# A change to a kernel

A Trainium2 kernel in raw Bass. Each change is traced through the code before it is run; then its result is given, and at the end why.

## The inputs

From the reference program:

~~~python
D_MODEL = 1024
BATCH = 1
SEQ = 512
DEPTH = 2
GRID_W = 64
CTX_LEN = 256
N_MIXERS = 2
N_FNET_LAYERS = (DEPTH + 1) // 2
N_RWKV_LAYERS = DEPTH // 2
N_VRES_LAYERS = N_RWKV_LAYERS - 1
FNET_GROUPS = 4
FNET_GROUP_DIM = D_MODEL // FNET_GROUPS
HEAD_SIZE = 64
N_HEADS = D_MODEL // HEAD_SIZE
D_DECAY_LORA = 64
D_AAA_LORA = 64
D_MV_LORA = 32
D_GATE_LORA = 128
N_DIRS = 2
N_EXPERTS = 16
D_EXPERT = 1024
CAPACITY_FACTOR = 2
NORM_EPS = 1e-6
LNX_EPS = 64e-5
CHUNK = 128
D_MIX = D_MODEL
GMLP_HEADS = 4
GMLP_HEAD_DIM = 64
GMLP_W = GMLP_HEADS * GMLP_HEAD_DIM
SSD_HEADS = 6
SSD_HEAD_DIM = 64
SSD_W = SSD_HEADS * SSD_HEAD_DIM
SSD_GROUPS = 2
SSD_STATE = 64
SSD_CONV = 4
SSD_XBC = SSD_W + 2 * SSD_GROUPS * SSD_STATE
MLA_HEADS = 6
MLA_NOPE = 64
MLA_ROPE = 32
MLA_V = 64
MLA_W = MLA_HEADS * MLA_V
MLA_Q_RANK = 384
MLA_KV_RANK = 256
ROPE_BASE = 10000.0
D_FF = 4 * D_MODEL
EPS = 1e-6
IN_WIDTHS = (2 * GMLP_W, SSD_W, SSD_XBC, SSD_HEADS, MLA_Q_RANK, MLA_KV_RANK, MLA_ROPE)
def setup_inputs(seed=0):
    out = dict(first_inputs(seed))
    for name, value in second_inputs(seed + 1).items():
        if name != "x":
            out[name + "_2"] = value
    return out
def setup_inputs(seed=0):
    import zlib
    import numpy as np
    out = dict(_drawn_inputs(seed))
    spreads = {}
    factors = {'ada_b': 3.055,
     'fnet_bo': 8.0,
     'rw_w1': 3.51,
     'rw_w2': 3.481,
     'rw_lnx_b': 8.0,
     'gmlp_v_norm_g_2': 8.0,
     'gmlp_b_s_2': 8.0,
     'ssd_conv_b_2': 2.832,
     'ssd_norm_g_2': 4.084,
     'mla_q_norm_g_2': 8.0,
     'mla_kv_norm_g_2': 8.0,
     'final_norm_g_2': 2.816}
    for name, (base, spread) in spreads.items():
        noise = np.random.default_rng([zlib.crc32(name.encode()), seed]).standard_normal(out[name].shape)
        drawn = base * np.exp(spread * noise) if base else spread * noise
        out[name] = __import__('jax').numpy.asarray(drawn.astype(out[name].dtype))
    for name, factor in factors.items():
        out[name] = (out[name] * factor).astype(out[name].dtype)
    return out
~~~

## The kernel

This version passes the check below. Parts that the changes do not touch are left out, as marked.

~~~python
import math
from contextlib import ExitStack
import numpy as np
import concourse.bass as bass
from concourse import mybir
F32 = mybir.dt.float32
F32R = mybir.dt.float32r
ALU = mybir.AluOpType
ACT = mybir.ActivationFunctionType
AX = mybir.AxisListType.X
P = 128
D = 1024
KT = D // P
TX, TC = 512, 256
TA = TX + TC
# ... lines 16 to 29 left out
    off, at = 0, {}
# ... lines 31 to 35 left out
        at[name] = off
# ... lines 37 to 39 left out
def weight_plan(a):
    plan = []
    def cols(name, src, width=256):
        n = src.shape[1]
        for i, c in enumerate(range(0, n, width)):
            plan.append((f"{name}.{i}", src[:, c:min(n, c + width)]))
    def ada(i):
        cols(f"ada{i}", a["ada_w"][i])
    def moe(i):
        plan.append((f"router{i}", a["moe_router"][i]))
        def part(nm, e):
            for r in range(2):
                for n in range(2):
                    plan.append((f"w{nm}{i}.{e}.{r}.{n}",
# ... lines 54 to 61 left out
    plan.append(("dftC", a["dftC"]))
    plan.append(("dftTc", a["dftTc"]))
    plan.append(("dftT.0", a["dftT"][:, 0:TX]))
    plan.append(("dftT.1", a["dftT"][:, TX:2 * TX]))
    cols("fwo", a["fnet_wo"][0])
    moe(0)
    ada(1)
    plan.append(("w1", a["w1cat"]))
    plan.append(("w2", a["w2cat"]))
    plan.append(("a1", a["a1cat"]))
    plan.append(("a2", a["a2cat"]))
    cols("wk", a["rw_wk"][0])
    cols("wv", a["rw_wv"][0])
    cols("wr", a["rw_wr"][0])
    plan.append(("g1", a["rw_g1"][0]))
    plan.append(("g2", a["rw_g2"][0]))
    for n in range(5):
        plan.append((f"hold.{n}", None))
    cols("wo", a["rw_wo"][0])
    moe(1)
    for l in range(2):
        w = a["w_in_2"][l]
# ... lines 84 to 95 stand in the diff
        for half in range(2):
            for i in range(8 * half, 8 * half + 8):
                plan.append((f"i{l}.m1.{i}", a["mlp_w1_2"][l, :, 256 * i:256 * i + 256]))
            for n in range(2):
                for r in range(4 * half, 4 * half + 4):
                    plan.append((f"i{l}.m2.{n}.{r}",
                                 a["mlp_w2_2"][l, 512 * r:512 * r + 512, 512 * n:512 * n + 512]))
    return plan
def build(nc, a, out, table):
    marks = {}
    ctx = ExitStack()
    with ctx:
        def sb(name, shape):
            return ctx.enter_context(nc.sbuf_tensor(name, shape, F32))
        def semaphore(name):
# ... lines 111 to 116 left out
        H, H_r = both("H", [P, KT, TA])
# ... lines 118 to 129 left out
        SCRW = 22900
        scr, scr_r = both("scr", [P, SCRW])
        ps = ctx.enter_context(nc.psum_tensor("ps", [P, 8, 512], F32))
        dram = {s: nc.dram_tensor(f"st_{s}", (P, KT, TA), F32).ap() for s in STREAMS}
        def S(off, *dims, of=scr):
            n = int(np.prod(dims))
            assert off + n <= SCRW, (off, dims)
            t = of[:, off:off + n]
            if len(dims) == 2:
                return t.rearrange("p (a b) -> p a b", b=dims[1])
            if len(dims) == 3:
                return t.rearrange("p (a b c) -> p a b c", b=dims[1], c=dims[2])
            if len(dims) == 4:
                return t.rearrange("p (a b c d) -> p a b c d", b=dims[1], c=dims[2], d=dims[3])
            return t
        sems = {
            "T": semaphore("tensor_done"), "V": semaphore("vector_done"),
            "A": semaphore("scalar_done"), "G": semaphore("pool_done"),
            "const": semaphore("constants_loaded"), "out": semaphore("output_stored"),
        }
        for i in range(NSLOT):
            sems[f"slot{i}"] = semaphore(f"weight_slot_{i}_loaded")
        for i in range(5):
            sems[f"st{i}"] = semaphore(f"stage_tile_{i}_stored_by_pool")
            sems[f"sa{i}"] = semaphore(f"stage_tile_{i}_stored_by_scalar")
        for i in range(2):
            sems[f"ld{i}"] = semaphore(f"chunk_buffer_{i}_loaded")
        sems["aux"] = semaphore("stage_constants_loaded")
        tensor_done, vector_done, scalar_done, pool_done = (sems[e] for e in "TVAG")
        inputs_in, constants_in, output_out = sems["const"], sems["aux"], sems["out"]
        count = dict.fromkeys(sems, 0)
        waited = {}
        def did(e, ins, name=None, by=1):
            count[e] += by
            if name is not None:
                assert name not in marks, name
                marks[name] = (e, count[e])
        def at(step):
            e, v = table.get(step, ("T", 1)) if not table else table[step]
            return sems[e], v
        def later(eng, step):
            e, v = table.get(step, ("T", 1)) if not table else table[step]
            fresh = waited.get((eng.engine, e), 0) < v
            if fresh:
                waited[eng.engine, e] = v
            return fresh
        def own(eng, e):
            waited[eng.engine, e] = count[e]
            return sems[e], count[e]
# ... lines 179 to 186 left out
        def bank(pe, key):
            b = nbank[0] % 8
            nbank[0] += 1
            if owner[b] is not None:
                if later(pe, "free." + owner[b]):
                    pe.wait_ge(*at("free." + owner[b]))
            owner[b] = key
            marks["bank." + key] = ("bank", b)
            return ps[:, b, :]
        def tile(eng, key):
            if later(eng, key):
                eng.wait_ge(*at(key))
            return ps[:, table["bank." + key][1] if table else 0, :]
        plan = weight_plan(a)
        place = {name: (i % NSLOT, src.shape if src is not None else None) for i, (name, src) in enumerate(plan)}
        def weight(pe, name, of=ring):
            if later(pe, "w." + name):
                pe.wait_ge(*at("w." + name))
            s, (rows, cols) = place[name]
            n = max(1, rows // P)
            return of[0:min(P, rows), s, 0:n * cols].rearrange("p (k c) -> p k c", c=cols)
        block = ctx.enter_context(nc.Block())
        @block.sync
        def _(sp):
            def load(dst, src, name):
                did("const", sp.dma_start(dst, src).then_inc(inputs_in, 16), by=16)
# ... lines 213 to 220 left out
            for i, (name, src) in enumerate(plan):
# ... lines 222 to 225 left out
                if i >= NSLOT:
                    if later(sp, "wf." + plan[i - NSLOT][0]):
                        sp.wait_ge(*at("wf." + plan[i - NSLOT][0]))
                rows, cols = src.shape
                n = max(1, rows // P)
                dst = ring[0:min(P, rows), i % NSLOT, 0:n * cols].rearrange("p (k c) -> p k c", c=cols)
                did(f"slot{i % NSLOT}", sp.dma_start(dst, src.rearrange("(k p) c -> p k c", p=min(P, rows))).then_inc(sems[f"slot{i % NSLOT}"], 16), "w." + name, by=16)
            if later(sp, "final"):
                sp.wait_ge(*at("final"))
            did("out", sp.dma_start(out.rearrange("(k p) t -> p k t", p=P), H[:, :, 0:TX]).then_inc(output_out, 16), by=16)
            sp.wait_ge(sems["out"], 16)
        V, A_, T_, G_ = "V", "A", "T", "G"
# ... lines 238 to 241 left out
        def residual_scalar(act, tag, segs, norm, tiles=range(KT)):
            w = sum(s[1] for s in segs)
            for m in tiles if norm in EARLY else ():
                if later(act, f"{tag}.x{m}"):
                    act.wait_ge(*at(f"{tag}.x{m}"))
                did(A_, act.activation(H[:, m, 0:w], X[:, m, 0:w], ACT.Square).then_inc(scalar_done, 1), f"{norm}.sq{m}")
        def norm_sum(dve, norm, k, w):
# ... lines 249 to 252 left out
            did(V, dve.tensor_tensor(H[:, 0, 0:w], H[:, 0, 0:w], H[:, k, 0:w], ALU.add).then_inc(vector_done, 1))
# ... lines 254 to 256 left out
        def norm_scalar(act, tag, segs, n, shift):
            w = sum(s[1] for s in segs)
            rs = small_rs
            for k in range(KT) if tag not in EARLY else ():
                did(A_, act.activation(H[:, k, 0:w], X[:, k, 0:w], ACT.Square).then_inc(scalar_done, 1), f"{tag}.sq{k}")
            for s0, sn in segs:
                t = tile(act, f"{tag}.ss{s0}")
                did(A_, act.activation(rs[:, s0:s0 + sn], t[:, 0:sn], ACT.Sqrt, bias=eps[:, 0:1], scale=1.0 / D).then_inc(scalar_done, 1), f"free.{tag}.ss{s0}")
# ... lines 265 to 272 left out
        def norm_tensor(pe, tag, segs):
            if later(pe, f"{tag}.sum"):
                pe.wait_ge(*at(f"{tag}.sum"))
            for s0, sn in segs:
                b = bank(pe, f"{tag}.ss{s0}")
                did(T_, pe.matmul(b[:, 0:sn], ones[:, :], H[:, 0, s0:s0 + sn], start=True, stop=True).then_inc(tensor_done, 1), f"{tag}.ss{s0}")
# ... lines 279 to 324 left out
        def ada_vector(dve, i):
# ... lines 326 to 335 left out
            for n in range(2):
                sc = ada[:, 24 * n + 8:24 * n + 16, :]
                g = vec[:, VEC["norm_g"] + 16 * i + 8 * n:VEC["norm_g"] + 16 * i + 8 * n + 8]
                did(V, dve.scalar_tensor_tensor(gsc[:, n, :, :], sc, 1.0,
                                                g.unsqueeze(2).to_broadcast([P, KT, 2]), ALU.add, ALU.mult).then_inc(vector_done, 1), f"gsc{i}.{n}")
            dve.wait_ge(*own(dve, V))
        def part(dve, i, n):
            t = tile(dve, f"ada{i}.{n}")
            o = VEC["ada_b"] + 48 * i + 12 * n
            did(V, dve.tensor_tensor(ada[:, 12 * n:12 * n + 12, :], t[:, 0:24].rearrange("p (m c) -> p m c", c=2),
                                     vec[:, o:o + 12].unsqueeze(2).to_broadcast([P, 12, 2]), ALU.add).then_inc(vector_done, 1), f"free.ada{i}.{n}")
# ... lines 347 to 404 left out
        def fnet_scalar(act):
            for tt in range(6):
                for g in range(1, 4, 2):
                    t = tile(act, f"f1.{tt}.{g}")
                    did(A_, act.activation(Z[:, tt, g, :], t, ACT.Copy).then_inc(scalar_done, 1), f"free.f1.{tt}.{g}")
        def fnet_vector(dve):
# ... lines 411 to 414 left out
            for s0, sn in (SEGS[1], SEGS[0]):
                for d in range(KT):
                    t = tile(dve, f"f2.{d}.{s0}")
                    did(V, dve.tensor_copy(H[:, d, s0:s0 + sn], t[:, 0:sn]).then_inc(vector_done, 1), f"free.f2.{d}.{s0}")
# ... lines 419 to 421 left out
            for k in range(KT):
                for i, (s0, sn) in enumerate(SEGS):
                    did(V, dve.tensor_scalar(X[:, k, s0:s0 + sn], X[:, k, s0:s0 + sn], fb[:, k, i:i + 1], None, ALU.add).then_inc(vector_done, 1))
# ... lines 425 to 1043 left out
        def rows(q):
            return slice(64 * q, 64 * q + 64)
# ... lines 1046 to 1078 left out
        def wkv_scalar(act):
# ... lines 1080 to 1090 left out
            did("sa0", act.dma_start(MD[:, :, :], a["md"].rearrange("p (d c) -> p d c", d=2)).then_inc(sems["sa0"], 16), by=16)
            did("sa0", act.dma_start(LM[:, :, :], a["lm"].rearrange("p (d c) -> p d c", d=2)).then_inc(sems["sa0"], 16), "wkvc", by=16)
            for u, d, c, img, first in steps[0]:
                for n, s in chunk_streams(d, False):
                    did(f"sa{1 + d}", act.dma_start(LD[:, d, n, :].rearrange("p (k t) -> p k t", t=CH),
                                                dram[s][:, :, c * CH:c * CH + CH]).then_inc(sems[f"sa{1 + d}"], 16), by=16)
# ... lines 1097 to 1099 left out
            for n, pair in enumerate(steps):
                for u, d, c, img, first in pair:
                    for q in range(2):
                        t = tile(act, f"T{u}.{q}")
                        did(A_, act.activation(odd(BKT[d], q), t.rearrange("p (h c) -> p h c", c=CH), ACT.Copy).then_inc(scalar_done, 1), f"free.T{u}.{q}")
                for l in range(1, LEVELS):
                    for u, d, c, img, first in pair:
                        for g in range(2):
                            t = tile(act, f"G{u}.{l}.{g}")
                            did(A_, act.activation(GT[d][:, 4 * g:4 * g + 4, :], pairs(t), ACT.Copy).then_inc(scalar_done, 1), f"free.G{u}.{l}.{g}")
                    if n + 1 < len(steps) and l >= 4:
                        exps(*steps[n + 1][l - 4])
                for u, d, c, img, first in pair:
                    for g in range(2):
                        t = tile(act, f"Q{u}.{g}")
                        did(A_, act.activation(QB[d][:, 4 * g:4 * g + 4, :], pairs(t), ACT.Copy).then_inc(scalar_done, 1), f"free.Q{u}.{g}")
                for u, d, c, img, first in pair:
                    for g in range(2):
                        t = pairs(tile(act, f"S{u}.{g}"))
                        for q in range(2):
                            did(A_, act.activation(odd(SV[d][rows(1 - q), 8 * g:8 * g + 8, :], q), t[rows(1 - q)], ACT.Copy).then_inc(scalar_done, 1))
                        marks[f"free.S{u}.{g}"] = (A_, count[A_])
        def wkv_vector(dve):
# ... lines 1123 to 1131 left out
            def scan(u, d, c, img, first):
# ... lines 1133 to 1136 left out
                did(V, dve.tensor_tensor_scan(cs, RST, lw, 0.0, ALU.mult, ALU.add).then_inc(vector_done, 1))
                dve.wait_ge(*own(dve, V))
                did(V, dve.tensor_tensor(EM, CS, ld[:, 4, :], ALU.subtract).then_inc(vector_done, 1), f"cs{u}")
            def tildes(u, d, c, img, first):
# ... lines 1141 to 1150 left out
                for q in range(2):
                    did(V, dve.tensor_tensor(b[rows(q), :, 1 - q, :], v3(ld[rows(q), 3, :]), v3(EN[rows(q)]), ALU.mult).then_inc(vector_done, 1))
                    did(V, dve.tensor_tensor(b[rows(q), :, q, :], v3(ld[rows(q), 0, :]), v3(EN[rows(q)]), ALU.mult).then_inc(vector_done, 1))
# ... lines 1154 to 1160 left out
            for n, pair in enumerate(steps):
# ... lines 1162 to 1169 left out
                for u, d, c, img, first in pair:
                    if later(dve, f"nm{u}.0"):
                        dve.wait_ge(*at(f"nm{u}.0"))
                    did(V, dve.tensor_tensor(XI[d][:, :, :], NM[d][0], idb, ALU.add).then_inc(vector_done, 1), f"xi{u}.0.0")
# ... lines 1174 to 1177 left out
                for u, d, c, img, first in pair:
                    for g in range(2):
                        t = tile(dve, f"V{u}.{g}")[0:64, :].rearrange("p (j q c) -> p j q c", q=2, c=CH)
                        for q in range(2):
                            did(V, dve.tensor_copy(odd(SV[d][rows(q), 8 * g:8 * g + 8, :], q), t[:, :, q, :]).then_inc(vector_done, 1))
                        marks[f"free.V{u}.{g}"] = (V, count[V])
                for l in range(1, LEVELS):
                    for u, d, c, img, first in pair:
                        for g in range(2):
                            t = pairs(tile(dve, f"P{u}.{l}.{g}"))
                            x = XI[d][:, 4 * g:4 * g + 4, :]
                            did(V, dve.tensor_tensor(x, t, x, ALU.add).then_inc(vector_done, 1), f"xi{u}.{l}.{g}")
# ... lines 1190 to 1207 left out
                for u, d, c, img, first in pair:
                    for g in range(2):
                        t = pairs(tile(dve, f"Z{u}.{g}"))
                        z = ZS[d][:, 4 * g:4 * g + 4, :]
                        did(V, dve.tensor_tensor(z, t, z, ALU.add).then_inc(vector_done, 1), f"free.Z{u}.{g}")
# ... lines 1213 to 1323 left out
        def post_pool(pool):
            for m in range(KT):
# ... lines 1326 to 1332 left out
                did(G_, pool.tensor_tensor(YC, YC, BV, ALU.add).then_inc(pool_done, 1))
                pool.wait_ge(*own(pool, G_))
                did(G_, pool.tensor_tensor(YA[:, m, :], YC, PL[m % 4][:, 4, :], ALU.mult).then_inc(pool_done, 1), f"yo.{m}")
        def post_vector(dve):
            def centre(m):
# ... lines 1338 to 1342 left out
                did(V, dve.scalar_tensor_tensor(YC, t, -1.0 / 64, YA[:, m, :], ALU.mult, ALU.add).then_inc(vector_done, 1), f"free.mu.{m}")
                t = tile(dve, f"bo.{m}")
                did(V, dve.tensor_tensor(BV, t, PL[m % 4][:, 3, :], ALU.mult).then_inc(vector_done, 1), f"free.bo.{m}")
            def bonus(m):
# ... lines 1347 to 1352 left out
                did(V, dve.tensor_tensor(pl[:, 1, :], pl[:, 1, :], pl[:, 2, :], ALU.add).then_inc(vector_done, 1))
# ... lines 1354 to 1371 left out
        def post_scalar(act):
            def loads(m):
                for n, s in enumerate(("r", "kd0", "kd1", "v", "g")):
                    did(f"sa{m % 4}", act.dma_start(PL[m % 4][:, n, :], dram[s][:, m, 0:TX]).then_inc(sems[f"sa{m % 4}"], 16), by=16)
# ... lines 1376 to 1423 left out
        CQ = S(4096, 3, TX)
        CKV = S(5632, 2, TX)
        QT = S(6656, 6, TX)
        KTT = S(9728, 6, TX)
        VT = S(12800, 4, 384)
        PB = S(14336, 2, 512)
        PTT = S(15360, 2, 512)
        TR = S(16384, 2, 512)
# ... lines 1432 to 1444 stand in the diff
            hk = f"n2{l}"
            for m in range(3):
                w = weight(pe, f"{t0}cq.{m // 2}")
                b = bank(pe, f"{t0}cq{m}")
                for k in range(KT):
                    if later(pe, f"{hk}.h{k}"):
                        pe.wait_ge(*at(f"{hk}.h{k}"))
                    ins = pe.matmul(b, w[:, k, (m % 2) * P:(m % 2) * P + P], H[:, k, 0:TX], start=k == 0, stop=k == KT - 1)
                did(T_, ins.then_inc(tensor_done, 1), f"{t0}cq{m}")
                if m:
                    marks[f"wf.{t0}cq.{m // 2}"] = (T_, count[T_])
            marks[f"wf.{t0}cq.0"] = marks[f"wf.{t0}cq.0"] if f"wf.{t0}cq.0" in marks else (T_, count[T_])
            w = weight(pe, f"{t0}ckv")
            for m in range(2):
                b = bank(pe, f"{t0}ckv{m}")
                for k in range(KT):
                    ins = pe.matmul(b, w[:, k, m * P:m * P + P], H[:, k, 0:TX], start=k == 0, stop=k == KT - 1)
# ... lines 1462 to 1472 stand in the diff
                for m in range(n):
                    if later(pe, f"{t0}q{nm}{m}"):
# ... lines 1475 to 1509 stand in the diff
                h, i = ORDER[n]
                if later(pe, f"{t0}qt{h}"):
                    pe.wait_ge(*at(f"{t0}qt{h}"))
                if later(pe, f"{t0}kt{h}"):
                    pe.wait_ge(*at(f"{t0}kt{h}"))
# ... lines 1515 to 1518 left out
                pe.matmul(b[:, 0:w], QT[0:96, h, i * P:i * P + P], KTT[0:96, h, 0:w], start=True, stop=False)
# ... lines 1520 to 1528 left out
            def value(n):
# ... lines 1530 to 1535 left out
                for j in range(i + 1):
                    ins = pe.matmul(b[rows(h % 2), 0:P], VT[:, j, 64 * h:64 * h + 64], PTT[:, n % 2, j * P:j * P + P],
# ... lines 1538 to 1547 left out
        def mla_scalar(act, l):
            t0 = f"i{l}."
            for nm, n, o in (("cq", 3, CQ), ("ckv", 2, CKV)):
                for m in range(n):
                    t = tile(act, f"{t0}{nm}{m}")
                    did(A_, act.activation(o[:, m, :], t, ACT.Copy).then_inc(scalar_done, 1), f"{t0}c{nm}{m}")
                    did(A_, act.activation(TQ[:, m + (3 if nm == "ckv" else 0), :], t, ACT.Square).then_inc(scalar_done, 1), f"{t0}q{nm}{m}")
                    marks[f"free.{t0}{nm}{m}"] = (A_, count[A_])
            for nm, n, c in (("cq", 384, 0), ("ckv", 256, 1)):
# ... lines 1557 to 1564 stand in the diff
            def soft(n):
                h, i = ORDER[n]
                w = (i + 1) * P
                t = tile(act, f"{t0}sc{n}")
                if later(act, f"{t0}mx{n}"):
# ... lines 1570 to 1575 left out
            def turned(n):
# ... lines 1577 to 1582 left out
                did(A_, act.activation(PTT[:, n % 2, 0:w], t[:, 0:w], ACT.Copy).then_inc(scalar_done, 1), f"free.{t0}pt{n}")
            N = len(ORDER)
            for n in range(N + 1):
                if n < N:
                    soft(n)
                if n >= 1:
                    turned(n - 1)
        def mla_vector(dve, l):
# ... lines 1591 to 1599 stand in the diff
            did(V, dve.tensor_copy(KTT[HR, :, :], KW[HR, :].unsqueeze(1).to_broadcast([32, 6, TX])).then_inc(vector_done, 1))
            for nm, n, c, o, g in (("cq", 3, 0, CQ, "qg"), ("ckv", 2, 1, CKV, "kvg")):
                if later(dve, f"free.{t0}s{nm}"):
                    dve.wait_ge(*at(f"free.{t0}s{nm}"))
                did(V, dve.reciprocal(RC[:, c, :], RC[:, c, :]).then_inc(vector_done, 1))
                dve.wait_ge(*own(dve, V))
                for m in range(n):
                    if later(dve, f"{t0}c{nm}{m}"):
                        dve.wait_ge(*at(f"{t0}c{nm}{m}"))
                    did(V, dve.scalar_tensor_tensor(o[:, m, :], o[:, m, :], col(g, n * l + m), RC[:, c, :],
                                                    ALU.mult, ALU.mult).then_inc(vector_done, 1))
# ... lines 1611 to 1624 stand in the diff
            def mx(n):
                h, i = ORDER[n]
                w = (i + 1) * P
                t = tile(dve, f"{t0}sc{n}")
                did(V, dve.tensor_reduce(AST[:, 0, n:n + 1], t[:, 0:w], AX, ALU.max).then_inc(vector_done, 1))
                dve.wait_ge(*own(dve, V))
                did(V, dve.tensor_scalar(AST[:, 1, n:n + 1], AST[:, 0, n:n + 1], -SCALE, None, ALU.mult).then_inc(vector_done, 1), f"{t0}mx{n}")
# ... lines 1632 to 1639 left out
            def outv(n):
                h, i = ORDER[n]
                t = tile(dve, f"{t0}o{n}")
                did(V, dve.tensor_copy(MIX[rows(h % 2), 5 + h // 2, i * P:i * P + P], t[rows(h % 2), 0:P]).then_inc(vector_done, 1), f"free.{t0}o{n}")
# ... lines 1644 to 1658 left out
        def gmlp_pool(pool, l):
            did("aux", pool.dma_start(WST, a["wsT"][l].rearrange("h s t -> s h t")).then_inc(constants_in, 16), by=16)
            did("aux", pool.dma_start(GBC, a["vng"][l]).then_inc(constants_in, 16), by=16)
            did("aux", pool.dma_start(GB, a["gbs"][l].rearrange("p (m t) -> p m t", t=P)).then_inc(constants_in, 16), by=16)
            did("aux", pool.dma_start(CAUS, a["caus"]).then_inc(constants_in, 16), f"gmc{l}", by=16)
# ... lines 1664 to 1702 left out
        def gmlp_vector(dve, l):
# ... lines 1704 to 1722 left out
            for m in range(2):
                t = tile(dve, f"{t0}gm{m}").rearrange("p (c t) -> p c t", t=P)
                mm = MIX[:, m, :].rearrange("p (c t) -> p c t", t=P)
                did(V, dve.tensor_tensor(mm, t, GB[:, m, :].unsqueeze(1).to_broadcast([P, 4, P]), ALU.add).then_inc(vector_done, 1), f"free.{t0}gm{m}")
# ... lines 1727 to 1741 left out
        DTW = [scr[0:6, 5632 + 512 * n:6144 + 512 * n] for n in range(5)]
        SEL6 = scr[0:6, 8192 - 2560:8192 - 2560 + 768]
# ... lines 1744 to 1746 left out
        SM6 = small[0:6, 64:68]
        CAU2 = S(21792, P)
        SE = S(5632 + 2560 - 1024, 2, 512)
        def ssd_pool(pool, l):
            did("aux", pool.dma_start(SM6, a["sm6"]).then_inc(constants_in, 16), by=16)
            did("aux", pool.dma_start(CAU2, a["caus"]).then_inc(constants_in, 16), by=16)
            did("aux", pool.dma_start(small[0:6, 72:74], a["sm6"][:, 0:2]).then_inc(constants_in, 16), f"ssc{l}", by=16)
            if later(pool, f"i{l}.sdt"):
                pool.wait_ge(*at(f"i{l}.sdt"))
            did("aux", pool.dma_start(H[0:6, 0, 0:768], a["sel6"]).then_inc(constants_in, 16), by=16)
            did("aux", pool.dma_start(H[0:6, 1, 0:512], a["rst128"]).then_inc(constants_in, 16), f"ssd2{l}", by=16)
        HF = H[:, :, :].rearrange("p k t -> p (k t)")
        DT = [HF[0:6, 2 * TA + 512 * n:2 * TA + 512 * n + 512] for n in range(5)]
        SELH = HF[0:6, 0:768].rearrange("p (h c) -> p h c", c=P)
        RS6 = HF[0:6, TA:TA + 512]
# ... lines 1762 to 1773 stand in the diff
                    b = bank(pe, f"{t0}{nm}{m}")
                    for k in range(KT):
                        ins = pe.matmul(b, w[:, k, (m % 2) * P:(m % 2) * P + P], H[:, k, 0:TX], start=k == 0, stop=k == KT - 1)
                    did(T_, ins.then_inc(tensor_done, 1), f"{t0}{nm}{m}")
                    if m % 2 or m == n - 1:
                        marks[f"wf.{t0}{nm}.{m // 2}"] = (T_, count[T_])
# ... lines 1780 to 1802 left out
            for g in range(2):
                b = bank(pe, f"{t0}cb{g}")
                for c in range(4):
                    ins = pe.matmul(b[:, c * P:c * P + P], XBC[rows(g), 3, c * P:c * P + P], XBC[rows(g), 4, c * P:c * P + P],
# ... lines 1807 to 1844 left out
        def ssd_scalar(act, l):
# ... lines 1846 to 1853 left out
            did(A_, act.activation(small[0:6, 70:71], SM6[:, 2 + l:3 + l], ACT.Exp).then_inc(scalar_done, 1), f"{t0}ln")
# ... lines 1855 to 1861 left out
            for h in range(6):
                t = tile(act, f"{t0}ab{h}")
                did(A_, act.activation(ABS[:, h, :], t, ACT.Copy).then_inc(scalar_done, 1), f"free.{t0}ab{h}")
            for c in range(4):
                t = tile(act, f"{t0}tok{c}")
                did(A_, act.activation(TOK[:, c, :], t, ACT.Copy).then_inc(scalar_done, 1), f"free.{t0}tok{c}")
# ... lines 1868 to 1882 left out
        def DTB(l):
            return [scr[0:6, 17408 + 512 * n:17920 + 512 * n] for n in range(2)]
        def ssd_vector(dve, l):
            t0 = f"i{l}."
# ... lines 1887 to 1894 stand in the diff
                t = tile(dve, f"{t0}xbc{m}")
                did(V, dve.tensor_copy(RAW[:, m, :], t).then_inc(vector_done, 1), f"free.{t0}xbc{m}")
                dve.wait_ge(*own(dve, V))
                cw = [col("convw", 20 * l + 5 * j + m) for j in range(4)]
                did(V, dve.tensor_scalar(XBC[:, m, :], RAW[:, m, :], cw[3], col("convb", 5 * l + m), ALU.mult, ALU.add).then_inc(vector_done, 1))
                for j in (2, 1, 0):
                    s = 3 - j
                    dve.wait_ge(*own(dve, V))
                    did(V, dve.scalar_tensor_tensor(XBC[:, m, s:TX], RAW[:, m, 0:TX - s], cw[j], XBC[:, m, s:TX],
                                                    ALU.mult, ALU.add).then_inc(vector_done, 1))
                marks[f"{t0}cv{m}"] = (V, count[V])
            if later(dve, f"{t0}ln"):
                dve.wait_ge(*at(f"{t0}ln"))
# ... lines 1908 to 1911 left out
            did(V, dve.scalar_tensor_tensor(DT[3], y0, 0.0, y1, ALU.max, ALU.add).then_inc(vector_done, 1))
# ... lines 1913 to 1915 left out
            did(V, dve.tensor_tensor_scan(DT[4], RS6, DT[0], 0.0, ALU.mult, ALU.add).then_inc(vector_done, 1), f"{t0}ac")
# ... lines 1917 to 1957 left out
            for c in range(4):
# ... lines 1959 to 1962 left out
                for g in range(2):
                    dd = DEC[rows(g), 1, 6 * c + 3 * g:6 * c + 3 * g + 3].unsqueeze(2).to_broadcast([64, 3, 64])
                    did(V, dve.tensor_tensor(STT_[rows(g), :].rearrange("p (h c) -> p h c", c=64),
                                             HS[rows(g), c, :].rearrange("p (h c) -> p h c", c=64), dd, ALU.mult).then_inc(vector_done, 1))
                dve.wait_ge(*own(dve, V))
                did(V, dve.tensor_tensor(HS[:, c + 1, :], t[:, 0:192], STT_, ALU.add).then_inc(vector_done, 1), f"free.{t0}st{c}")
                dve.wait_ge(*own(dve, V))
            marks[f"{t0}hs"] = (V, count[V])
            for m in range(3):
# ... lines 1972 to 1974 left out
                for q in range(2):
                    if later(dve, f"{t0}ea{2 * m + q}"):
                        dve.wait_ge(*at(f"{t0}ea{2 * m + q}"))
                    did(V, dve.tensor_tensor(MIX[rows(q), 2 + m, :], to[rows(q), :], ABS[rows(q), 2 * m + q, :], ALU.mult).then_inc(vector_done, 1))
                marks[f"free.{t0}yo{m}"] = (V, count[V])
                dve.wait_ge(*own(dve, V))
                did(V, dve.tensor_tensor(y, ta, y, ALU.add).then_inc(vector_done, 1), f"free.{t0}ya{m}")
                dve.wait_ge(*own(dve, V))
                did(V, dve.scalar_tensor_tensor(y, XBC[:, m, :], col("ssdd", 3 * l + m), y, ALU.mult, ALU.add).then_inc(vector_done, 1))
# ... lines 1984 to 2059 left out
        def mlp_scalar(act, l):
            t0 = f"i{l}."
            slots = mlp_slots(l)
            def high_weights(j):
# ... lines 2064 to 2066 left out
                if j >= 2:
                    if later(act, "wf." + slots[j - 2][4]):
                        act.wait_ge(*at("wf." + slots[j - 2][4]))
                did(A_, act.activation(WHI[j % 2], ring[:, place[name][0], :], ACT.Copy).then_inc(scalar_done, 1), f"wh.{name}")
            high_weights(0)
            for k in range(KT):
                did(A_, act.activation(HHI[:, k, :], H[:, k, 0:TX], ACT.Copy).then_inc(scalar_done, 1), f"{t0}hh{k}")
            high_weights(1)
            for j, (half, kind, i, n, name) in enumerate(slots):
                if kind == 1:
# ... lines 2077 to 2082 left out
                    for f in (16 * half + 2 * i, 16 * half + 2 * i + 1):
                        if later(act, f"{t0}rl{f}"):
                            act.wait_ge(*at(f"{t0}rl{f}"))
                        if half and f == 16:
                            if later(act, f"wf.{slots[15][4]}"):
                                act.wait_ge(*at(f"wf.{slots[15][4]}"))
                        did(A_, act.activation(HBH[:, f % 16, :], RL[:, f % 2, :], ACT.Copy).then_inc(scalar_done, 1), f"{t0}hbh{f}")
# ... lines 2090 to 2093 left out
        def mlp_vector(dve, l):
# ... lines 2095 to 2103 left out
            for k in range(KT):
                if later(dve, f"{t0}hh{k}"):
                    dve.wait_ge(*at(f"{t0}hh{k}"))
                did(V, dve.tensor_tensor(H_r[:, k, 0:TX], H[:, k, 0:TX], HHI[:, k, :].bitcast(F32), ALU.subtract).then_inc(vector_done, 1), f"{t0}hl{k}")
# ... lines 2108 to 2170 left out
        def _(dve):
# ... lines 2172 to 2178 left out
            did(V, dve.tensor_scalar(small[:, 32:40], vec[:, VEC["ka"]:VEC["ka"] + 8], -1.0, 1.0, ALU.mult, ALU.add).then_inc(vector_done, 1))
            for st in stages():
# ... lines 2181 to 2186 left out
                elif st == "fg":
                    norm_vector(dve, st, XSEG, vgain("final_g", 0), False)
                    dve.wait_ge(*own(dve, V))
                    for k in range(KT):
                        did(V, dve.tensor_copy(X[:, k, 0:TX], H[:, k, 0:TX]).then_inc(vector_done, 1))
# ... lines 2192 to 2195 left out
                elif st == "end":
                    if STOP is None:
                        norm_vector(dve, st, XSEG, vgain("fin2", 0), False)
                    else:
# ... lines 2200 to 2204 left out
                        did(V, dve.tensor_copy(H[:, :, 0:TX], X[:, :, 0:TX]).then_inc(vector_done, 1))
# ... lines 2206 to 2293 left out
def constants():
# ... lines 2295 to 2315 left out
    for d in range(2):
        strict, incl = (s < t, s <= t) if d == 0 else (s > t, s >= t)
        md.append(np.tile(np.concatenate([strict, incl], 1), (2, 1)))
        for l in range(LEVELS):
            lo, hi = (s >> l, t >> l) if d == 0 else (t >> l, s >> l)
            lm.append(np.tile((lo % 2 == 0) & (hi == lo + 1), (2, 1)))
    c["md"] = np.concatenate(md, 1)
    c["lm"] = np.concatenate(lm, 1)
# ... lines 2324 to 2328 left out
    c["sel6"] = c["sel6"].reshape(6, -1)
    inv = np.power(np.float32(10000.0), -np.arange(16, dtype=f) / np.float32(16))
    ang = np.arange(TX, dtype=f)[None] * inv[:, None].astype(f)
    co, si = np.cos(ang.astype(np.float64)), np.sin(ang.astype(np.float64))
    c["rope"] = np.concatenate([np.concatenate([co, co], 0), np.concatenate([-si, si], 0)], 1)
# ... lines 2334 to 2336 left out
def layout(x):
    c = constants()
    n = {k: np.asarray(v) for k, v in x.items()}
    parts = {
        "norm_g": feature_cols(n["norm_g"].reshape(4, D)), "fnet_bo": feature_cols(n["fnet_bo"]),
        "mix": feature_cols(n["rw_mix"][0]), "w0": feature_cols(n["rw_w0"][0]), "a0": feature_cols(n["rw_a0"][0]),
        "kk": feature_cols(n["rw_kk"]), "ka": feature_cols(n["rw_ka"]), "rk": feature_cols(n["rw_rk"].reshape(1, D)),
# ... lines 2344 to 2346 left out
        "convw": feature_cols(n["ssd_conv_w_2"].reshape(8, 640)), "convb": feature_cols(n["ssd_conv_b_2"]),
        "ssdg": feature_cols(n["ssd_norm_g_2"]), "qg": feature_cols(n["mla_q_norm_g_2"]),
        "kvg": feature_cols(n["mla_kv_norm_g_2"]), "ssdd": feature_cols(np.repeat(n["ssd_d_2"], 64, axis=1)),
        "c": np.stack([feature_cols(n["c"]), feature_cols(n["c_ctx"][None])], 2).reshape(P, 16), "iop": c.pop("iop"), "selc": c.pop("selc"),
    }
    vecs = np.zeros((P, NVEC), np.float32)
    for k, v in parts.items():
# ... lines 2354 to 2372 stand in the diff
def kernel(**inputs):
    import concourse.bacc as bacc
    from concourse.bass_utils import run_bass_kernel_spmd
    arrays = layout(inputs)
    table = {}
    for _ in range(2):
# ... lines 2379 to 2381 left out
        out = nc.dram_tensor("outT", (D, TX), F32, kind="ExternalOutput").ap()
# ... lines 2383 to 2385 left out
~~~

## The check

Each version is built for the chip and then run in the instruction-level simulator with its race detector on. The run must end, and the outputs must be finite and agree with the reference within bounds. A version can fail by a data race, a semaphore race, a deadlock, NaN or inf, wrong values, a read of memory that it has not written, or a refusal by the build. The simulator fills memory that was never written with NaN and refuses most reads of bytes that still belong to an earlier tile. The race detector takes semaphore waits and drains, with what follows from them, as order. Queue order serves between TensorE's matmuls and transposes, except in the row-tile case below; on another engine it does not order a compute instruction's write after an earlier compute instruction's read, whatever the distance. It also counts as data races, when nothing orders them, two engines on one PSUM bank and 32-partition quadrant, reads included; two matmuls from different row tiles of one tiling mode into one bank and quadrant; and two Pool instructions in which different Q7 cores both read or both write the same 16 partitions, the cores being counted from each operand's start partition. A wait on an engine's compute instruction covers its earlier compute instructions. Most reads of SBUF or PSUM bytes last written under another tensor's name are refused, padding included.

## Change 1, to the kernel above

~~~diff
--- before.py
+++ after.py
@@ -84,12 +84,10 @@
         cols(f"i{l}.cq", w[:, 1542:1926])
         plan.append((f"i{l}.ckv", w[:, 1926:2182]))
         plan.append((f"i{l}.kr", a["krcat"][l]))
-        plan.append((f"i{l}.qb", a["mla_w_qb_2"][l]))
-        plan.append((f"i{l}.qs", a["qbsw"][l]))
-        plan.append((f"i{l}.kvb", a["mla_w_kvb_2"][l]))
+        cols(f"i{l}.qb", a["qbcat"][l], 512)
+        plan.append((f"i{l}.kvb", a["kvbcat"][l]))
         plan.append((f"i{l}.v", w[:, 256:512]))
         plan.append((f"i{l}.u", w[:, 0:256]))
-        plan.append((f"i{l}.dt", w[:, 1536:1542]))
         cols(f"i{l}.xbc", w[:, 896:1536])
         cols(f"i{l}.z", w[:, 512:896])
         cols(f"i{l}.wout", a["w_out_2"][l])
@@ -1432,13 +1430,17 @@
         TQ = S(17408, 5, 512)
         RC = S(19968, 2, 512)
         KW = S(20992, 512)
+        KX = S(17408, 2, 512)
+        DTR = scr[0:6, 22140:22652]
         NEG = S(21504, P)
         AST = S(21632, 4, 24)
         SCALE = 1.0 / math.sqrt(96.0)
         HR = slice(64, 96)
+        HS_ = slice(96, 128)
         ORDER = [(h, i) for h in range(6) for i in range(4)]
         def mla_pool(pool, l):
-            did("aux", pool.dma_start(TR[HR, :, :], a["rope"].rearrange("p (s t) -> p s t", s=2)).then_inc(constants_in, 16), by=16)
+            did("aux", pool.dma_start(TR[HR, 0, :], a["rope"][:, 0:TX]).then_inc(constants_in, 16), by=16)
+            did("aux", pool.dma_start(TR[HS_, 0, :], a["rope"][:, TX:2 * TX]).then_inc(constants_in, 16), by=16)
             did("aux", pool.dma_start(NEG, a["neg"]).then_inc(constants_in, 16), f"mlac{l}", by=16)
         def mla_tensor(pe, l):
             t0 = f"i{l}."
@@ -1462,11 +1464,10 @@
                 did(T_, ins.then_inc(tensor_done, 1), f"{t0}ckv{m}")
             marks[f"wf.{t0}ckv"] = (T_, count[T_])
             w = weight(pe, f"{t0}kr")
-            for s in range(2):
-                b = bank(pe, f"{t0}kr{s}")
-                for k in range(KT):
-                    ins = pe.matmul(b[HR, :], w[:, k, 32 * s:32 * s + 32], H[:, k, 0:TX], start=k == 0, stop=k == KT - 1)
-                did(T_, ins.then_inc(tensor_done, 1), f"{t0}kr{s}")
+            b = bank(pe, f"{t0}kr")
+            for k in range(KT):
+                ins = pe.matmul(b, w[:, k, :], H[:, k, 0:TX], start=k == 0, stop=k == KT - 1)
+            did(T_, ins.then_inc(tensor_done, 1), f"{t0}kr")
             marks[f"wf.{t0}kr"] = (T_, count[T_])
             for nm, n in (("cq", 3), ("ckv", 2)):
                 b = bank(pe, f"{t0}s{nm}")
@@ -1475,35 +1476,28 @@
                         pe.wait_ge(*at(f"{t0}q{nm}{m}"))
                     ins = pe.matmul(b, ones[:, :], TQ[:, m + (3 if nm == "ckv" else 0), :], start=m == 0, stop=m == n - 1)
                 did(T_, ins.then_inc(tensor_done, 1), f"{t0}s{nm}")
-            w = weight(pe, f"{t0}qb")
-            w2 = weight(pe, f"{t0}qs")
             for h in range(6):
+                w = weight(pe, f"{t0}qb.{h // 4}")
                 b = bank(pe, f"{t0}q{h}")
-                b2 = bank(pe, f"{t0}qw{h}")
                 if later(pe, f"{t0}ncq"):
                     pe.wait_ge(*at(f"{t0}ncq"))
                 for k in range(3):
-                    ins = pe.matmul(b[0:96, :], w[:, k, 96 * h:96 * h + 96], CQ[:, k, :], start=k == 0, stop=k == 2)
+                    ins = pe.matmul(b, w[:, k, P * (h % 4):P * (h % 4) + P], CQ[:, k, :], start=k == 0, stop=k == 2)
                 did(T_, ins.then_inc(tensor_done, 1), f"{t0}q{h}")
-                for k in range(3):
-                    ins = pe.matmul(b2[HR, :], w2[:, k, 32 * h:32 * h + 32], CQ[:, k, :], start=k == 0, stop=k == 2)
-                did(T_, ins.then_inc(tensor_done, 1), f"{t0}qw{h}")
-            marks[f"wf.{t0}qb"] = (T_, count[T_])
-            marks[f"wf.{t0}qs"] = (T_, count[T_])
+                if h in (3, 5):
+                    marks[f"wf.{t0}qb.{h // 4}"] = (T_, count[T_])
             w = weight(pe, f"{t0}kvb")
             if later(pe, f"{t0}nckv"):
                 pe.wait_ge(*at(f"{t0}nckv"))
-            for h in range(6):
-                b = bank(pe, f"{t0}k{h}")
+            for j in range(3):
+                b = bank(pe, f"{t0}k{j}")
                 for k in range(2):
-                    ins = pe.matmul(b[0:64, :], w[:, k, 128 * h:128 * h + 64], CKV[:, k, :], start=k == 0, stop=k == 1)
-                did(T_, ins.then_inc(tensor_done, 1), f"{t0}k{h}")
+                    ins = pe.matmul(b, w[:, k, P * j:P * j + P], CKV[:, k, :], start=k == 0, stop=k == 1)
+                did(T_, ins.then_inc(tensor_done, 1), f"{t0}k{j}")
             for tt in range(4):
                 b = bank(pe, f"{t0}vt{tt}")
                 for k in range(2):
-                    rhs = w[:, k, :].rearrange("p (h s c) -> p h s c", s=2, c=64)[:, :, 1, :]
-                    ins = pe.matmul(b[:, 0:384].rearrange("p (h c) -> p h c", c=64), CKV[:, k, tt * P:tt * P + P], rhs,
-                                    start=k == 0, stop=k == 1)
+                    ins = pe.matmul(b[:, 0:384], CKV[:, k, tt * P:tt * P + P], w[:, k, 384:768], start=k == 0, stop=k == 1)
                 did(T_, ins.then_inc(tensor_done, 1), f"{t0}vt{tt}")
             marks[f"wf.{t0}kvb"] = (T_, count[T_])
             def score(n):
@@ -1557,8 +1551,13 @@
                 t = tile(act, f"{t0}s{nm}")
                 did(A_, act.activation(RC[:, c, :], t, ACT.Sqrt, bias=eps[:, 0:1], scale=1.0 / n).then_inc(scalar_done, 1), f"free.{t0}s{nm}")
             for h in range(6):
-                t = tile(act, f"{t0}k{h}")
-                did(A_, act.activation(KTT[0:64, h, :], t[0:64, :], ACT.Copy).then_inc(scalar_done, 1), f"free.{t0}k{h}")
+                t = tile(act, f"{t0}q{h}")
+                did(A_, act.activation(QT[0:64, h, :], t[0:64, :], ACT.Copy).then_inc(scalar_done, 1), f"{t0}qn{h}")
+            for j in range(3):
+                t = tile(act, f"{t0}k{j}")
+                for q in range(2):
+                    did(A_, act.activation(KTT[0:64, 2 * j + q, :], t[rows(q), :], ACT.Copy).then_inc(scalar_done, 1))
+                marks[f"free.{t0}k{j}"] = (A_, count[A_])
             for tt in range(4):
                 t = tile(act, f"{t0}vt{tt}")
                 did(A_, act.activation(VT[:, tt, :], t[:, 0:384], ACT.Copy).then_inc(scalar_done, 1), f"free.{t0}vt{tt}")
@@ -1591,9 +1590,10 @@
             t0 = f"i{l}."
             if later(dve, f"mlac{l}"):
                 dve.wait_ge(*at(f"mlac{l}"))
-            for s in range(2):
-                t = tile(dve, f"{t0}kr{s}")
-                did(V, dve.tensor_tensor(TQ[HR, s, :] if False else KTT[HR, s, :], t[HR, :], TR[HR, s, :], ALU.mult).then_inc(vector_done, 1), f"free.{t0}kr{s}")
+            t = tile(dve, f"{t0}kr")
+            did(V, dve.tensor_copy(DTR, t[0:6, :]).then_inc(vector_done, 1), f"{t0}dtr")
+            did(V, dve.tensor_tensor(KTT[HR, 0, :], t[HR, :], TR[HR, 0, :], ALU.mult).then_inc(vector_done, 1))
+            did(V, dve.tensor_tensor(KTT[HR, 1, :], t[HS_, :], TR[HS_, 0, :], ALU.mult).then_inc(vector_done, 1), f"free.{t0}kr")
             dve.wait_ge(*own(dve, V))
             did(V, dve.tensor_tensor(KW[HR, :], KTT[HR, 0, :], KTT[HR, 1, :], ALU.add).then_inc(vector_done, 1))
             dve.wait_ge(*own(dve, V))
@@ -1611,14 +1611,12 @@
                 marks[f"{t0}n{nm}"] = (V, count[V])
             for h in range(6):
                 t = tile(dve, f"{t0}q{h}")
-                did(V, dve.tensor_copy(QT[0:64, h, :], t[0:64, :]).then_inc(vector_done, 1))
-                did(V, dve.tensor_tensor(QT[HR, h, :], t[HR, :], TR[HR, 0, :], ALU.mult).then_inc(vector_done, 1), f"free.{t0}q{h}")
-                t = tile(dve, f"{t0}qw{h}")
-                if h:
-                    dve.wait_ge(*own(dve, V))
-                did(V, dve.tensor_tensor(KW[HR, :], t[HR, :], TR[HR, 1, :], ALU.mult).then_inc(vector_done, 1), f"free.{t0}qw{h}")
+                did(V, dve.tensor_tensor(QT[HR, h, :], t[HR, :], TR[HR, 0, :], ALU.mult).then_inc(vector_done, 1))
+                if later(dve, f"{t0}qn{h}"):
+                    dve.wait_ge(*at(f"{t0}qn{h}"))
+                did(V, dve.tensor_tensor(KX[HR, h % 2, :], t[HS_, :], TR[HS_, 0, :], ALU.mult).then_inc(vector_done, 1), f"free.{t0}q{h}")
                 dve.wait_ge(*own(dve, V))
-                did(V, dve.tensor_tensor(QT[HR, h, :], QT[HR, h, :], KW[HR, :], ALU.add).then_inc(vector_done, 1), f"{t0}qt{h}")
+                did(V, dve.tensor_tensor(QT[HR, h, :], QT[HR, h, :], KX[HR, h % 2, :], ALU.add).then_inc(vector_done, 1), f"{t0}qt{h}")
             for h in range(6):
                 marks[f"{t0}kt{h}"] = (A_, 0)
             N = len(ORDER)
@@ -1762,12 +1760,6 @@
         SEH = HF[:, 5120:6144].rearrange("p (b n) -> p b n", b=2)
         def ssd_tensor(pe, l):
             t0 = f"i{l}."
-            w = weight(pe, f"{t0}dt")
-            b = bank(pe, f"{t0}dt")
-            for k in range(KT):
-                ins = pe.matmul(b[0:6, :], w[:, k, :], H[:, k, 0:TX], start=k == 0, stop=k == KT - 1)
-            did(T_, ins.then_inc(tensor_done, 1), f"{t0}dt")
-            marks[f"wf.{t0}dt"] = (T_, count[T_])
             for nm, n in (("xbc", 5), ("z", 3)):
                 for m in range(n):
                     w = weight(pe, f"{t0}{nm}.{m // 2}")
@@ -1887,8 +1879,7 @@
             y0, y1 = DTB(l)
             if later(dve, f"ssc{l}"):
                 dve.wait_ge(*at(f"ssc{l}"))
-            t = tile(dve, f"{t0}dt")
-            did(V, dve.tensor_scalar(y0, t[0:6, :], SM6[:, l:l + 1], None, ALU.add).then_inc(vector_done, 1), f"free.{t0}dt")
+            did(V, dve.tensor_scalar(y0, DTR, SM6[:, l:l + 1], None, ALU.add).then_inc(vector_done, 1))
             dve.wait_ge(*own(dve, V))
             did(V, dve.scalar_tensor_tensor(y1, y0, -1.0, y0, ALU.mult, ALU.max).then_inc(vector_done, 1), f"{t0}ady")
             for m in range(5):
@@ -2354,19 +2345,23 @@
         vecs[:, VEC[k]:VEC[k] + v.shape[1]] = v
     w_in, qb = n["w_in_2"], n["mla_w_qb_2"].reshape(2, 384, 6, 96)
     kr = w_in[:, :, 2182:2214]
+    krcat = np.zeros((2, D, P), np.float32)
+    krcat[:, :, 0:6], krcat[:, :, 64:96] = w_in[:, :, 1536:1542], kr
+    krcat[:, :, 96:112], krcat[:, :, 112:128] = kr[:, :, 16:], kr[:, :, :16]
     arrays = {
         "vecs": vecs, "xT": n["x"][0].T, "ctxT": n["ctx"][0].T,
         "w1cat": n["rw_w1"][0].transpose(1, 0, 2).reshape(D, P), "a1cat": n["rw_a1"][0].transpose(1, 0, 2).reshape(D, P),
         "w2cat": n["rw_w2"][0].reshape(P, D), "a2cat": n["rw_a2"][0].reshape(P, D),
-        "krcat": np.concatenate([kr, kr[:, :, 16:], kr[:, :, :16]], 2),
-        "qbsw": np.concatenate([qb[..., 80:96], qb[..., 64:80]], 3).reshape(2, 384, 192),
+        "krcat": krcat,
+        "kvbcat": n["mla_w_kvb_2"].reshape(2, 256, 6, 2, 64).transpose(0, 1, 3, 2, 4).reshape(2, 256, 768),
+        "qbcat": np.concatenate([qb, qb[..., 80:96], qb[..., 64:80]], 3).reshape(2, 384, 768),
         "wsT": n["gmlp_w_s_2"].transpose(0, 1, 3, 2),
         "vng": np.repeat(n["gmlp_v_norm_g_2"][:, None, :], P, axis=1),
         "gbs": np.repeat(n["gmlp_b_s_2"].reshape(2, 2, 2, 128).transpose(0, 2, 1, 3).reshape(2, 2, 256), 64, axis=1),
         "sm6": np.concatenate([n["ssd_dt_bias_2"].T, n["ssd_a_log_2"].T], 1),
     }
     for k in ("ada_w", "fnet_wo", "rw_wr", "rw_wk", "rw_wv", "rw_wo", "rw_g1", "rw_g2", "moe_router", "moe_wg",
-              "moe_wu", "moe_wd", "w_in_2", "mla_w_qb_2", "mla_w_kvb_2", "w_out_2", "mlp_w1_2", "mlp_w2_2"):
+              "moe_wu", "moe_wd", "w_in_2", "w_out_2", "mlp_w1_2", "mlp_w2_2"):
         arrays[k] = n[k]
     arrays.update(c)
     return {k: np.ascontiguousarray(v) for k, v in arrays.items()}
~~~

### Trace

1. The diff in order.
 - Plan: `qb`, `qs` become `cols(qb, qbcat, 512)`; `kvb` now comes from `kvbcat`; `dt` is dropped.
 - Buffers: `KX` = scr 17408..18432 and `DTR` = scr[0:6, 22140:22652]; `HS_` = partitions 96:128.
 - `mla_pool`: three DMAs on `aux`, rope halves to `TR[HR,0]` and `TR[HS_,0]`.
 - `mla_tensor`: one `kr` bank instead of two; six `q` banks instead of twelve; three `k` banks instead of six; V reads columns 384:768.
 - `mla_scalar`: copies `QT[0:64]` and splits each `k` bank over two heads.
 - `mla_vector`: `DTR` copy, `HS_` rope products, `KX`.
 - `ssd`: `dt` matmul and its tile wait go; `y0` reads `DTR`.
 - `layout`: new `krcat`, `qbcat`, `kvbcat`.

2. Do the ring shapes fit? `qb.0` is 384 x 512: n = 3, 1536 words. `qb.1` is 384 x 256: 768. `kvb` is 256 x 768: 1536. `kr` is 1024 x 128: 1024. An existing 1024 x 256 weight takes 8 x 256 = 2048 words. They fit. `cols` names them `qb.0` and `qb.1`, matching `h // 4` for h = 0..3 and 4..5. `if h in (3, 5)` marks `wf.qb.0` and `wf.qb.1`. The SP loop takes the `wf` names from the plan, so the dropped `dt` leaves no request there. The PE uses weights in plan order, so no slot is held across a later need.

3. Are the values right? Each head in `qbcat` is 96 + 16 + 16 = 128 columns. Rows 96:112 hold original 80:96 and rows 112:128 hold 64:80. Rope's second half is `concatenate([-si, si])`, now in `TR[HS_,0]`, so row 96 meets -si as before. `krcat` puts `kr[16:]` at 96:112 and `kr[:16]` at 112:128, the same swap. Its columns 0:6 are w_in 1536:1542, the old `dt` slice. `kvbcat` transposes (6,2,64) to (2,6,64), so K is columns 0:384. Bank `k{j}` holds head 2j on rows 0:64 and head 2j+1 on rows 64:128, copied by `KTT[0:64, 2*j+q]` from `t[rows(q)]`. For j = 2 these are heads 4 and 5. V at 384:768 is head-major, as `VT[:, j, 64*h...]` needs.

4. The `kr` bank: `tile(dve, kr)` waits on the PE, then quadrants 0, 2 and 3 are read by VectorE alone. `free.kr` is on the last of them. `KTT[HR,0]` and `KTT[HR,1]` are disjoint, and `own` precedes their sum. Operand legality: the product has one PSUM input and one SBUF input, both at partition 96, and an output at 64. Two SBUF inputs in different quadrants never occur, so the hang described in the Trainium skill's VectorE page does not apply. The activation from rows 64:128 to 0:64 keeps 64 partitions, with dim 0 as the partition dim.

5. The `q{h}` bank is read by two engines. ScalarE reads rows 0:64, quadrants 0 and 1. VectorE meanwhile reads `t[HR]`, quadrant 2. Is that a bank collision? By the Trainium skill's PSUM page, different quadrants of one bank may be accessed at once. The third access, `t[HS_]`, follows `wait_ge(qn{h})`, so `free.q{h}` also covers ScalarE's read. This closes for h = 0, 3 and 5 alike.

6. Does `KX` overwrite live `TQ`? `TQ[:,0]` and `TQ[:,1]` are read by the `scq` matmuls. VectorE waits on `free.{t0}scq`, a ScalarE instruction behind that matmul, before normalising. That covers the reads and ScalarE's earlier square writes. Inside the loop, h = 2 rewrites slot 0, last read by the add of h = 0. The `own` wait at h = 1 counts that add. The last trip, h = 5, rewrites slot 1 after the `own` of h = 4, which covers the add of h = 3.

7. `QT[0:64]` is now written by ScalarE. Could an earlier user of scr 6656..9728 still be active? ScalarE waits for `q{h}` on the PE, the PE waited on `ncq`, and VectorE made `ncq` after its own phase entry and after `mlac`. VectorE's earlier knowledge is inherited, and for l = 1 the PE wait covers the old score reads. The score waits on `qt{h}`, and VectorE passed `qn{h}` before that add, so both halves of `QT` are ordered.

8. Banks and deadlock. New order: cq 0-2, ckv 3-4, kr 5, scq 6, sckv 7; q0..q5 on 0..5; k0 on 6, k1 on 7, k2 on 0; vt0..3 on 1..4; the next bank is 5, last owned by `q5`. `q0` needs `free.cq0` from ScalarE. `q5` needs `free.kr` from VectorE, issued early. `k2` needs `free.q0`, which needs `qn0`, which needs only the `q0` matmul. ScalarE takes squares, square roots, q, k, vt in the order the PE produces them. No cycle.

9. Does the first score still follow ScalarE's write of `KTT[0:64,0]`? `kt{h}` is `(A_, 0)`, no wait. If `sc0` takes the next bank, it waits on `free.q5`, hence `qn5`, which precedes the k copies. In the old count `sc0` was allocation 31 and bank 7's previous owner was allocation 23, `k2`. So the bank wait used to cover `k0` and no longer does. Lines 1515 to 1518, between the `kt` wait and the first matmul, are left out; they must hold the bank call and may hold another wait. The printed lines do not decide this; it stays an open risk.

10. `DTR`: does it collide in space? `AST` is 4 x 24 words and ends at 21728; `CAU2` ends at 21920. `DTR` ends at 22652, below 22900. `gmlp` runs between writer and reader, and the offsets of `WST`, `GBC`, `GB` and `CAUS` are left out. No printed buffer meets it. The same name `scr` is written and read, and the write in `mla_vector` is followed by many `own` waits before `ssd_vector`. For l = 1 the rewrite follows the l = 0 read with `own` waits between, and the PE wait on `kr` covers earlier matmuls.

11. `y0` at 17408 loses the PE wait on `dt`. Who else reads that range? `TQ`'s matmuls are covered by step 6, and `KX` is on partitions 64:96. PE reads in gmlp precede `gm1`, whose tile VectorE waits for. Any reader there on ScalarE or Pool is in omitted lines. The wait on `ssc` remains, and `own` still follows `y0`.

12. The `aux` semaphore: three increments of 16, with the named mark on the last and the total recorded. The wait is for the full count, so partial arrivals cannot meet it. `TR[HS_,0]` has the same columns as the old `TR[:,0]`, on other partitions. It is written by the DMA before `mlac` releases VectorE.

13. Weighing. Values, shapes, quadrants, bank rotation and the `KX` reuse all close. The riskiest new access is the split read of the `q{h}` bank by ScalarE and VectorE, closed by the quadrant split and `wait_ge(*at(f"{t0}qn{h}"))`. What remains rests on omitted lines: a race of `sc0` with the K copies if no further wait stands there, and the placement of `DTR` and `y0` against gmlp buffers. No printed line shows a fault, so the forecast is a pass, with a data race as the leading alternative.

Verdict before the run: it passes the check (chance of passing: 73 in 100).

### Result

The version failed with a data race.

~~~text
RaceCondition: Single-core race (core 0)
READ(scr) without proper synchronization with prior op WRITE(scr) which is Activation instruction #1184, but this READ is only synchronized with Activation instructions through #1183.
Prior Instruction I-26654 : ACT Activation wait:S[tensor_done]>=1584 out=[dt.float32@scr_set+9728:[[22900, 64], [1, 512]]] in=[dt.float32@ps_set+3584:[[4096, 64], [1, 512]], 0, 1, 0] func=ActivationFunctionType.Copy  update:S[scalar_done]++1
Current Instruction I-15158 :  PE Matmult wait:S[vector_done]>=1778 out=[dt.float32@ps_set+3072:[[4096, 128], [1, 128]]] in=[dt.float32@scr_set+9728:[[22900, 96], [1, 128]], dt.float32@scr_set+6656:[[22900, 96], [1, 128]]] start_tensor_calc=True stop_tensor_calc=False tile_size=(128, 128) tile_position=(0, 0) 
~~~

## Trying a fix

Step 9 found it: I-15158 is `sc0`, reading `KTT` head 0 at 9728; I-26654, Activation #1184, is its K copy from `k0`. The score's waits reach only #1183, `qn5`. The placeholder `(A_, 0)` must become the six real copy counts.

~~~diff
--- before.py
+++ after.py
@@ -1557,5 +1557,5 @@
                 t = tile(act, f"{t0}k{j}")
                 for q in range(2):
-                    did(A_, act.activation(KTT[0:64, 2 * j + q, :], t[rows(q), :], ACT.Copy).then_inc(scalar_done, 1))
+                    did(A_, act.activation(KTT[0:64, 2 * j + q, :], t[rows(q), :], ACT.Copy).then_inc(scalar_done, 1), f"{t0}kt{2 * j + q}")
                 marks[f"free.{t0}k{j}"] = (A_, count[A_])
             for tt in range(4):
@@ -1618,6 +1618,4 @@
                 dve.wait_ge(*own(dve, V))
                 did(V, dve.tensor_tensor(QT[HR, h, :], QT[HR, h, :], KX[HR, h % 2, :], ALU.add).then_inc(vector_done, 1), f"{t0}qt{h}")
-            for h in range(6):
-                marks[f"{t0}kt{h}"] = (A_, 0)
             N = len(ORDER)
             def mx(n):
~~~

Each score now waits for the K copy of its own head through the printed `kt{h}` wait. The copies need only the `k` matmuls, which the PE issues before any score, so no cycle arises. Each `kt` name is recorded once per layer, and no increment is added. The remaining risk is a second race hidden by this one, at `DTR` or `y0` against buffers on left-out lines; a pass is more likely. Chance of passing: 85 in 100.

The patched version failed with a semaphore race.

~~~text
SemaphoreRace: Pool (I-28366) increments semaphore 126:stage_constants_loaded from 224 to 240 and is not ordered after DVE (I-23145)'s wait for it >= 224, which can be met by Pool (I-28362) (incremented it to 192), Pool (I-28363) (incremented it to 208), Pool (I-28364) (incremented it to 224) and also by Pool (I-28363) (incremented it to 208), Pool (I-28364) (incremented it to 224) and this update: on hardware the wait may pass after either.
~~~

### A second try, on top of the first

The data race is gone; a fault that it hid now shows. The consecutive increments to 192, 208 and 224 are likely `ssd_pool`'s first three DMAs, whose total is `ssc0`; the update to 240 is then the `sel6` DMA after the `i0.sdt` wait. `ssd_vector` waits for `ssc0`. Before the change, `free.i0.dt` came after that wait, and the eighth bank after `dt` (five `xbc`, three `z`) needed it, so `z2` followed the wait, and likely `sdt` with it. The change removed that bank, and nothing printed replaces the order. A repair can order the `sel6` increment after the wait or after the counted increments. A Pool wait for the full count after the third DMA does the latter, whichever engine waits for `ssc`, in both layers.

~~~diff
--- before.py
+++ after.py
@@ -1748,4 +1748,5 @@
             did("aux", pool.dma_start(CAU2, a["caus"]).then_inc(constants_in, 16), by=16)
             did("aux", pool.dma_start(small[0:6, 72:74], a["sm6"][:, 0:2]).then_inc(constants_in, 16), f"ssc{l}", by=16)
+            pool.wait_ge(*own(pool, "aux"))
             if later(pool, f"i{l}.sdt"):
                 pool.wait_ge(*at(f"i{l}.sdt"))
~~~

`own(pool, "aux")` gives the count just recorded, 224 in layer 0, so all counted increments land before Pool issues `sel6`. Pool waits only for DMAs it has already issued, so no cycle arises, and no count or buffer changes. The risk left is another order that the dropped `dt` bank gave, such as `y0` or `DTR` against accesses on left-out lines. That weighs less than the clear cure of this message. Chance of passing: 83 in 100.

The patched version passed the check.

The passing run confirms that both reported races are gone; the patched version was not run on a chip. The patch cures both and keeps the change whole. It gives up Pool's freedom to issue the `sel6` DMA before its three loads have landed. The data-race edits were tested together, not singly. That the dropped `dt` bank had ordered `sdt` after the `ssc0` wait remains a guess at left-out lines.

## Why change 1 failed

The deciding rule for the scores is in the code: `later` emits a wait only for a count above what the engine already waited for, so `(A_, 0)` never yields one. A wait on VectorE brings only the ScalarE work that VectorE had waited for, directly or through another engine's waits. Before the change, `sc0` was allocation 31 with `cq0` as 0, and its bank was last owned by allocation 23, `k2`, whose ScalarE mark follows the copies of `k0` and `k1`. The change made them 21 and 13, and 13 is `q5`.

For the semaphore the rule is that an increment a wait did not count must be ordered after that wait, or after the increments it counted. Otherwise a late counted increment can be replaced by the new one.

A chip could be harmed: the Trainium skill's architecture page calls unsynchronised access by independent engines a real hazard. That was not run.

The trace in hindsight. Step 9 reached the exact pair and arithmetic: "the bank wait used to cover `k0` and no longer does". It left the matter open, and step 13 added "No printed line shows a fault". But the score's own K dependency was printed and empty, and `qt{h}` covers ScalarE's work only up to `qn{h}`, which precedes every `k` copy. A data race should have been the forecast.

Step 12 looked at the `mlac` increments alone, and step 11 rested on "The wait on `ssc` remains". Step 12's reason, "The wait is for the full count, so partial arrivals cannot meet it", is incomplete: a later increment that is ordered neither after the wait nor after the counted ones can fill the count. Neither asked what kept Pool's next `aux` increment behind that wait once the `dt` bank was gone. The printed lines raise the question, since only the wait for `sdt` stands between them. Where `sdt` is marked is left out, so they do not settle it.

The bank numbers in step 8 start at 0, while the message puts `k0` in bank 7, not 6. The shift of one leaves the ownership distances unchanged.

To carry over. When a change alters how many PSUM banks are taken ahead of a consumer, recount which key owned the consumer's bank. Treat any dependency marked with count 0 as no wait, so that bank reuse or another wait must be shown to cover it. When a bank is dropped, also ask which semaphore increments its reuse kept behind another engine's wait.
